# A change to a kernel

A Trainium2 kernel in raw Bass. Each change is traced through the code before it is run; then its result is given, and at the end why.

## The inputs

From the reference program:

~~~python
D_MODEL = 1024
BATCH = 1
SEQ = 256
DEPTH = 2
N_EVEN = (DEPTH + 1) // 2
N_ODD = DEPTH // 2
D_A = D_MODEL // 2
D_B = D_MODEL // 2
CONV_A = 31
CONV_B = 3
D_IN_EVEN = 2 * D_A + 3 * D_B
D_RNN = D_MODEL
RNN_BLOCK = 256
RNN_HEADS = D_RNN // RNN_BLOCK
CONV_C = 4
LRU_C = 8.0
N_EXPERTS = 16
N_EXPERT_GROUPS = 4
EXPERTS_PER_GROUP = N_EXPERTS // N_EXPERT_GROUPS
TOP_K = 2
D_EXPERT = D_MODEL
MOE_BLOCK = 128
LN_EPS = 1e-5
ALPHA = (2.0 * DEPTH) ** 0.25
BETA = (8.0 * DEPTH) ** -0.25
HEAD_DIM = 64
A_HEADS = 4
IDX_HEADS = 8
IDX_DIM = 64
DSA_TOPK_MAX = 256
DSA_IDX_SCALE = (IDX_HEADS ** -0.5) * (IDX_DIM ** -0.5)
B_HEADS = 4
MOBA_BLOCK = 256
MOBA_TOPK = 3
MOBA_Q_CHUNK = 64
C_HEADS = 8
Q_BLOCK = 128
D_FF = 2816
ROPE_THETA = 10000.0
RMS_EPS = 1e-6
A_WIDTH = A_HEADS * HEAD_DIM
B_WIDTH = B_HEADS * HEAD_DIM
C_WIDTH = C_HEADS * HEAD_DIM
MIX_WIDTH = A_WIDTH + B_WIDTH + C_WIDTH
IN_WIDTH = sum(IN_SIZES)
_drawn_inputs = setup_inputs
def setup_inputs(seed=0):
    out = dict(first_inputs(seed))
    for name, value in second_inputs(seed + 1).items():
        if name != "x":
            out[name + "_2"] = value
    return out
def setup_inputs(seed=0):
    import zlib
    import numpy as np
    out = dict(_drawn_inputs(seed))
    spreads = {}
    factors = {'even_a_ln_g': 2.682,
     'even_a_ln_b': 2.754,
     'odd_b_gate_a': 7.209,
     'odd_b_gate_x': 6.414,
     'a_q_norm_2': 6.952,
     'a_k_norm_2': 7.623,
     'b_q_norm_2': 7.714,
     'b_k_norm_2': 7.604,
     'c_q_norm_2': 6.119,
     'c_k_norm_2': 6.311}
    for name, (base, spread) in spreads.items():
        noise = np.random.default_rng([zlib.crc32(name.encode()), seed]).standard_normal(out[name].shape)
        drawn = base * np.exp(spread * noise) if base else spread * noise
        out[name] = __import__('jax').numpy.asarray(drawn.astype(out[name].dtype))
    for name, factor in factors.items():
        out[name] = (out[name] * factor).astype(out[name].dtype)
    return out
~~~

## The kernel

This version passes the check below. Parts that the changes do not touch are left out, as marked.

~~~python
from contextlib import ExitStack
import concourse.bass as bass
from concourse import mybir
ALU = mybir.AluOpType
ACT = mybir.ActivationFunctionType
AX = mybir.AxisListType.X
F32 = mybir.dt.float32
F32R = mybir.dt.float32r
I32 = mybir.dt.int32
P = 128
SEQ = 256
TB = SEQ // P
D = 1024
KC = D // P
SLOT = 2048
RAW_SLOTS = 6
SPLIT_SLOTS = 3
AHEAD = 3
DEPTH = 2
ALPHA = (2.0 * DEPTH) ** 0.25
LN_EPS = 1e-5
RMS_EPS = 1e-6
# ... lines 23 to 33 left out
CAP = 64
# ... lines 35 to 37 left out
MOE_OWN = 6
# ... lines 39 to 44 left out
D_FF = 2816
FF_COLS = 256
FF_GROUPS = D_FF // FF_COLS
FF_CHUNKS = 3 * FF_GROUPS
X_LAYERS = 5
HD = 64
IN_WIDTH = 3792
IN_COLS = 474
IN_GROUPS = IN_WIDTH // IN_COLS
AQ, AK, AV, IQ, IK, IW, BQ, BK, BV, CQ, CK, CV, CF, CG = (
    0, 256, 320, 384, 896, 960, 968, 1224, 1480, 1736, 2248, 2760, 3272, 3280)
NORM_REGIONS = ((AQ, 5), (BQ, 8), (CQ, 16))
NORM_FIRST = (0, 5, 13)
# ... lines 58 to 71 left out
C_ODD_OUT = C_GATES + 2
C_LAYERS = C_ODD_OUT + KC
C_FFN1 = 0
C_MIX_IN = C_FFN1 + FF_CHUNKS
C_MIX_OUT = C_MIX_IN + 2 * IN_GROUPS
C_FFN2 = C_MIX_OUT + KC
LAYER_CHUNKS = C_FFN2 + FF_CHUNKS
# ... lines 79 to 88 left out
        VEC_AT[_name] = _at
        _at += _rows
# ... lines 91 to 97 stand in the diff
        return self + (-n)
    def times(self, m):
        return N(self.base * m, *[(r, k * m) for r, k in self.terms])
# ... lines 101 to 116 left out
def build_program(nc, A, out):
    ctx = ExitStack()
    with ctx:
        base = (nc.sbuf_base + 63) // 64 * 64
        place = [base]
        def at(name, shape, dt=F32):
            cols = 1
            for s in shape[1:]:
                cols *= s
            t = nc.alloc_sbuf_tensor_at(name, shape, dt, offset=place[0])
            place[0] += (cols * 4 + 31) // 32 * 32
            assert place[0] <= nc.sbuf_usable_end, name
            return t
        def sem(name):
            return ctx.enter_context(nc.semaphore(name))
        raw = [at(f"raw{i}", [P, SLOT]) for i in range(RAW_SLOTS)]
        split_base = place[0]
        w_hi = [at(f"w_hi{i}", [P, SLOT], F32R) for i in range(SPLIT_SLOTS)]
        w_lo = [at(f"w_lo{i}", [P, SLOT], F32R) for i in range(SPLIT_SLOTS)]
        x = at("x", [P, TB, D])
        xt_base = place[0]
        xT_hi = at("xT_hi", [P, KC, SEQ], F32R)
        xT_lo = at("xT_lo", [P, KC, SEQ], F32R)
        ident = at("ident", [P, P])
# ... lines 141 to 143 left out
        earlier = at("earlier", [P, 4, 4])
# ... lines 145 to 147 left out
        vecs = at("vecs", [P, VEC_COLS])
# ... lines 149 to 154 left out
        rmeps = at("rmeps", [P, 1])
        onec = at("onec", [P, 1])
# ... lines 157 to 162 stand in the diff
        spt = at("spt", [P, 4, 8])
        head_gain = at("head_gain", [P, 6, HD])
        fb = at("fb", [P, C_HEADS])
        count_i = at("count_i", [P, 1], I32)
# ... lines 167 to 217 left out
        own = [at(f"moe_own{i}", [P, SLOT]) for i in range(MOE_OWN)]
# ... lines 219 to 224 left out
        xn = at("xn", [P, TB, D])
        sg = at("sg", [P, 2, 512])
        hb = at("hb", [P, 512])
        hT_hi = at("hT_hi", [P, 2, 2, SEQ], F32R)
        hT_lo = at("hT_lo", [P, 2, 2, SEQ], F32R)
        place[0] = region
        proj = at("proj", [P, TB, IN_WIDTH])
# ... lines 232 to 253 left out
        QKT_BYTES = 20 * SEQ * 4
        sq = nc.alloc_sbuf_tensor_at("sq", [P, TB, 16 * HD], F32, offset=after_qkt - QKT_BYTES)
        rt_d = nc.alloc_sbuf_tensor_at("rt_d", [P, TB, 9 * HD], F32, offset=after_qkt - QKT_BYTES + 8192)
        rt_p = nc.alloc_sbuf_tensor_at("rt_p", [P, TB, 9 * HD], F32, offset=after_qkt - QKT_BYTES + 12800)
        acc = ctx.enter_context(nc.psum_tensor("acc", [P, 4, 512], F32))
        W = ctx.enter_context(nc.psum_tensor("W", [P, 4, 512], F32))
        landed = [sem(f"landed{i}") for i in range(RAW_SLOTS)]
        hi_ready = sem("hi_ready")
        lo_ready = sem("lo_ready")
        used = sem("used")
# ... lines 264 to 270 left out
        xt_ps, xt_hi_s, xt_lo_s = sem("xt_ps"), sem("xt_hi_s"), sem("xt_lo_s")
        tm_act, tm_dve = sem("tm_act"), sem("tm_dve")
# ... lines 273 to 275 left out
        x_ready = sem("x_ready")
        ev = {n: sem("ev_" + n) for n in ("pad", "sig", "a", "bx", "tp", "tr", "product", "summed", "conv", "back", "mv", "std", "an", "an_ps", "silu", "done")}
        od = {n: sem("od_" + n) for n in ("pad", "tp", "tr", "xc", "hi", "lo", "gates", "ri", "nla", "exp", "m2", "sqrt", "h", "out_hi", "done", "sp", "sp2")}
        rt = {n: sem("rt_" + n) for n in ("logitsT", "logits_sb", "logits", "max", "exp", "chosen", "ranks", "counts", "ready")}
# ... lines 280 to 286 stand in the diff
        ov = [{n: sem(f"ov{i}_" + n) for n in ("landed", "free", "tensor", "scalar", "vector")} for i in range(DEPTH)]
        stored = sem("stored")
        block = ctx.enter_context(nc.Block())
        def slot_of(c):
            return c.base % RAW_SLOTS
        def split_slot(c):
            return c.base % SPLIT_SLOTS
# ... lines 294 to 305 left out
        def ov_done(o, step, k):
# ... lines 307 to 315 stand in the diff
            w = heads * HD
            src = proj[:, :, src_at:src_at + w].rearrange("p b (h d) -> p b h d", d=HD)
# ... lines 318 to 328 left out
        def _(sp):
# ... lines 330 to 340 left out
            def projection(c0, w, groups, n, first=0, after_moe=None):
                for j in range(first, groups):
                    for half in range(2):
                        i = 2 * j + half
                        load(c0 + i, rows(w, 512 * half, 4, n * j, n), (4, n),
                             None if after_moe is None or i >= RAW_SLOTS else (after_moe, i))
            def out_projection(c0, w, order=range(KC)):
                for i, k in enumerate(order):
                    load(c0 + i, rows(w, k * P, 1, 0, D), (1, D))
# ... lines 350 to 370 left out
            def more_rounds(layer, crowd):
                o = ov[layer]
                with crowd:
                    with sp.Fori(0, ROUNDS - 1) as r:
                        with sp.Fori(0, NE) as e:
                            for i, name in enumerate(("moe_w1", "moe_w3", "moe_w2")):
                                w = A[name][layer, bass.ds(e, 1)].rearrange("a k n -> (a k) n")
                                for kc in range(KC):
                                    sp.wait_ge(o["free"], N(KC * i + kc + 1, (r, 24 * NE), (e, 24)).v)
                                    pair = w[256 * (kc // 2):256 * (kc // 2 + 1), :].rearrange("(p k) n -> p k n", k=2)
                                    sp.dma_start(ov_raw, pair[:, kc % 2, :]).then_inc(o["landed"], 16)
            def ffn(c0, l, which):
                wg = A[f"ffn{which}_w_gate_2"][bass.ds(l, 1)].rearrange("a k n -> (a k) n")
                wu = A[f"ffn{which}_w_up_2"][bass.ds(l, 1)].rearrange("a k n -> (a k) n")
                wd = A[f"ffn{which}_w_down_2"][bass.ds(l, 1)].rearrange("a k n -> (a k) n")
                def up(w, c, j):
# ... lines 387 to 393 stand in the diff
                    load(c, src, (2, D))
# ... lines 395 to 398 left out
                for j in range(2):
# ... lines 400 to 405 left out
                    up(wu, c + 1, j + 1)
# ... lines 407 to 414 stand in the diff
                    for t in range(2):
# ... lines 416 to 427 left out
            for i, name in enumerate(("odd_w_gate_a", "odd_w_gate_x")):
                src = A[name].rearrange("a h (c p) j -> p (a h c) j", p=P)
# ... lines 430 to 436 stand in the diff
                w_out = A["w_out_2"][bass.ds(l, 1)].rearrange("a k n -> (a k) n")
# ... lines 438 to 446 stand in the diff
            def load_ln(i):
                which, layer = 1 + i % 2, i // 2
                pool.dma_start(lng[:], A[f"ln{which}_g"][layer].partition_broadcast(P)).then_inc(ln_in, 16)
# ... lines 450 to 496 left out
            layer_norm(0)
# ... lines 498 to 504 stand in the diff
                    pool.dma_start(head_gain[:, i, :], src).then_inc(mx["in"], 16)
                src = A["forget_bias_2"][bass.ds(l, 1)].rearrange("a d -> (a d)").partition_broadcast(P)
                pool.dma_start(fb[:], src).then_inc(mx["in"], 16)
# ... lines 508 to 512 left out
        def _(act):
            s = nc.scalar
            def split(c, cols=SLOT, after_moe=None):
                if after_moe is not None:
                    act.wait_ge(moe_used, MOE_LAYER * (after_moe + 1))
                act.wait_ge(landed[slot_of(c)], landed_count(c).v)
# ... lines 519 to 533 stand in the diff
                    split(c0 + (2 * j + AHEAD), n_after(c0 + (2 * j + AHEAD)))
                    act.wait_ge(used, (c0 + (2 * j + 2)).v)
                    s.activation(dst[:, 0, n * j:n * (j + 1)], W[:, (2 * j) % 4, 0:n], ACT.Copy).then_inc(tm_act, 1)
                    split(c0 + (2 * j + 1 + AHEAD), n_after(c0 + (2 * j + 1 + AHEAD)))
# ... lines 538 to 544 left out
            def layer_norm(i, c_next=None):
# ... lines 546 to 548 left out
                s.activation(std[:], mv[:, :, 1], ACT.Sqrt, bias=lneps[:]).then_inc(ln_std, 1)
# ... lines 550 to 557 stand in the diff
            projection(N(C_EVEN_IN), u_even, EVEN_IN // 512, 512)
# ... lines 559 to 599 left out
            def out_projection(c0):
                for k in range(KC):
                    split(c0 + (k + AHEAD), n_after(c0 + (k + AHEAD)) if k + AHEAD < KC else SLOT)
# ... lines 603 to 641 left out
            def more_rounds(layer):
                o = ov[layer]
                with act.Fori(0, ROUNDS - 1) as r:
                    with act.Fori(0, NE) as e:
                        k = N(0, (r, NE), (e, 1))
                        act.wait_ge(*ov_done(o, "gathered", k))
                        s.activation(xe[0][:, :, 0:CAP], W[:, 3, :].rearrange("p (k t) -> p k t", t=CAP), ACT.Copy).then_inc(o["scalar"], 1)
                        act.wait_ge(*ov_done(o, "turned", k))
                        s.activation(pickT[:], W[:, 2, 0:SEQ], ACT.Copy)
                        s.activation(gslot[:], W[:, 2, SEQ:SEQ + 1], ACT.Copy)
                        act.drain().then_inc(o["scalar"], 1)
                        act.wait_ge(o["free"], (k.times(24) + (KC + 1)).v)
                        s.activation(gated[:], W[:, 0, :], ACT.Silu).then_inc(o["scalar"], 1)
                        act.wait_ge(o["free"], (k.times(24) + (3 * KC + 1)).v)
                        s.activation(Y[:], W[:, 2, :], ACT.Copy, scale=gslot[:]).then_inc(o["scalar"], 1)
# ... lines 657 to 698 left out
            tail(N(C_ODD_OUT), 2)
# ... lines 700 to 716 stand in the diff
                    s.activation(sg[:, parity, :], W[:, 2 * parity, :], ACT.Silu).then_inc(ff["sg"], 1)
                split(c0 + 3)
# ... lines 719 to 727 left out
                for t in range(2):
                    for k in range(3):
                        i = 2 + 3 * (FF_GROUPS - 3 + t) + k
                        if i + AHEAD < FF_CHUNKS or not last:
# ... lines 732 to 747 stand in the diff
                        heads = slice(NORM_FIRST[r], NORM_FIRST[r] + n)
                        if j == NORM_GROUP[r] + 1:
                            act.wait_ge(mx["ss"], (lay.times(3) + (r + 1)).v)
# ... lines 751 to 776 left out
                for u in range(8):
# ... lines 778 to 780 left out
                    for h in range(4):
                        s.activation(Sb[:, u % 2, h, 0:n], Sb[:, u % 2, h, 0:n], ACT.Exp, bias=amax[:, u, h:h + 1],
                                     accum_out=asum[:, u, h:h + 1])
                    act.drain().then_inc(mx["p"], 1)
                    act.wait_ge(mx["t"], (lay.times(8) + (u + 1)).v)
# ... lines 786 to 806 stand in the diff
            v = nc.vector
            def rest(c, cols=SLOT):
                dve.wait_ge(hi_ready, (c + 1).v)
                v.tensor_tensor(w_lo[split_slot(c)][:, 0:cols], raw[slot_of(c)][:, 0:cols],
                                w_hi[split_slot(c)][:, 0:cols].bitcast(F32), ALU.subtract).then_inc(lo_ready, 1)
            def n_after(c):
                for a in (C_EVEN_OUT, C_ODD_OUT):
# ... lines 814 to 831 stand in the diff
                    rest(c0 + (2 * j + AHEAD), n_after(c0 + (2 * j + AHEAD)))
                    dve.wait_ge(used, (c0 + (2 * j + 2)).v)
                    v.tensor_copy(dst[:, 1, n * j:n * (j + 1)], W[:, (2 * j + 1) % 4, 0:n]).then_inc(tm_dve, 1)
                    rest(c0 + (2 * j + 1 + AHEAD), n_after(c0 + (2 * j + 1 + AHEAD)))
# ... lines 836 to 838 left out
            def layer_norm(i, ready, count):
# ... lines 840 to 865 left out
                v.drain()
# ... lines 867 to 872 stand in the diff
            v.memset(rmeps[:], RMS_EPS)
            v.memset(onec[:], 1.0)
# ... lines 875 to 1112 left out
            remainder(1, "out_hi", "done")
            tail(N(C_ODD_OUT), 2)
# ... lines 1115 to 1137 stand in the diff
                    dve.wait_ge(ff["sg"], n.v)
                    v.tensor_tensor(hb[:], W[:, 2 * parity + 1, :], sg[:, parity, :], ALU.mult)
                    v.drain().then_inc(ff["h"], 1)
                    hi, lo = (t[:, parity].rearrange("p a t -> p (a t)") for t in (hT_hi, hT_lo))
# ... lines 1142 to 1155 left out
                for t in range(2):
                    for k in range(3):
                        i = 2 + 3 * (FF_GROUPS - 3 + t) + k
                        if i + AHEAD < FF_CHUNKS or not last:
# ... lines 1160 to 1166 stand in the diff
                def head_sums(r):
                    n = NORM_REGIONS[r][1]
# ... lines 1169 to 1190 left out
                for j in range(IN_GROUPS):
# ... lines 1192 to 1195 left out
                            v.tensor_scalar(head_gain[:, i, :], head_gain[:, i, :], QK_SCALE, None, ALU.mult)
                    for r in range(3):
# ... lines 1198 to 1204 stand in the diff
                        dve.wait_ge(tm_act, N(9 + j, (l, IN_GROUPS)).v)
# ... lines 1206 to 1273 left out
                for u in range(8):
# ... lines 1275 to 1289 left out
                    if u < 6:
                        best_keys(u // 3, *((0, 3), (3, 6), (6, 8))[u % 3])
                        if u % 3 == 2:
# ... lines 1293 to 1317 stand in the diff
            def transposes(call, src, waits, first=None):
                def turn(q, b):
                    for kk in range(2):
                        k = 2 * q + kk
                        last = t.transpose(W[:, q, kk * SEQ + b * P:kk * SEQ + (b + 1) * P], src[:, b, k * P:(k + 1) * P], ident[:])
                    return last
                if first is not None:
                    pe.wait_ge(*first)
                    for q in range(4):
                        turn(q, 0)
                for sm, n in waits:
                    pe.wait_ge(sm, n)
                for q in range(4):
                    if first is None:
                        turn(q, 0)
# ... lines 1333 to 1345 stand in the diff
                        if half == 0 and j >= 2:
                            pe.wait_ge(tm_act, (before + (j - 1)).v)
                            pe.wait_ge(tm_dve, (before + (j - 1)).v)
                        hi, lo = w_hi[split_slot(c)], w_lo[split_slot(c)]
                        for k in range(4):
# ... lines 1351 to 1353 left out
                            for b in range(TB):
                                tok = slice(b * P, (b + 1) * P)
# ... lines 1356 to 1382 stand in the diff
            pe.wait_ge(consts, 1)
# ... lines 1384 to 1566 left out
            for h in range(RNN_HEADS):
                if h % 2 == 0:
                    pe.wait_ge(od["lo"], h // 2 + 1)
                for jc in range(2):
# ... lines 1571 to 1573 left out
                    for part, c in enumerate((ga, gx)):
                        for ic in range(2):
                            cols = slice((2 * h + ic) * 256 + jc * P, (2 * h + ic) * 256 + (jc + 1) * P)
                            last = exact(W[:, i % 4, part * SEQ:(part + 1) * SEQ], w_hi[split_slot(c)][:, cols], w_lo[split_slot(c)][:, cols],
                                         xT_hi[:, 2 * h + ic, :], xT_lo[:, 2 * h + ic, :], ic == 0, ic == 1)
                    last.then_inc(od["gates"], 1)
# ... lines 1580 to 1605 stand in the diff
                    up(c, 2 * (1 - j_par))
                    up(c + 1, 2 * (1 - j_par) + 1)
                    down(c + 2, j_par, n, first, False)
                group(c0 + 2, 0, h0 + 1, True)
                group(c0 + 5, 1, h0 + 2, False)
# ... lines 1611 to 1620 stand in the diff
                        pe.wait_ge(mx["qkd"], (lay + 1).times(2).v)
# ... lines 1622 to 1663 left out
                for u in range(8):
# ... lines 1665 to 1685 left out
                                            start=(kb == 0), stop=(kb == b))
# ... lines 1687 to 1703 stand in the diff
    import numpy as np
# ... lines 1705 to 1709 left out
    for name, a in {**inputs, "rope_cos": cos, "rope_sin": sin}.items():
        a = np.ascontiguousarray(a)
        arrays[f"in_{name}"] = a
        A[name] = nc.dram_tensor(f"in_{name}", a.shape, mybir.dt.from_np(a.dtype), kind="ExternalInput").ap()
# ... lines 1714 to 1717 left out
~~~

## The check

Each version is built for the chip and then run in the instruction-level simulator with its race detector on. The run must end, and the outputs must be finite and agree with the reference within bounds. A version can fail by a data race, a semaphore race, a deadlock, NaN or inf, wrong values, a read of memory that it has not written, or a refusal by the build. The simulator fills memory that was never written with NaN and refuses most reads of bytes that still belong to an earlier tile.

## Change 1, to the kernel above

~~~diff
--- before.py
+++ after.py
@@ -91,7 +91,8 @@
 VEC_COLS = _at
 class N:
     def __init__(self, base, *terms):
-        self.base, self.terms = base, terms
+        self.base = base + sum(r * k for r, k in terms if isinstance(r, int))
+        self.terms = tuple((r, k) for r, k in terms if not isinstance(r, int))
     def __add__(self, n):
         return N(self.base + n, *self.terms)
     def __sub__(self, n):
@@ -157,6 +158,7 @@
         stats = at("stats", [P, TB, 2, 6])
         mv = at("mv", [P, TB, 2])
         std = at("std", [P, TB])
+        squares = at("squares", [P, 4])
         rstd = at("rstd", [P, TB])
         nmr = at("nmr", [P, TB])
         sp8 = at("sp8", [P, 8])
@@ -280,7 +282,7 @@
         me = {n: sem("me_" + n) for n in ("pick", "ga", "xe", "pt", "pte", "sg", "h", "tr", "hT", "y", "sc")}
         moe_landed = [sem(f"moe_landed{i}") for i in range(MOE_SLOTS)]
         moe_used = sem("moe_used")
-        rm = {n: sem("rm_" + n) for n in ("ssa", "ssd", "std", "rs", "xa", "xd")}
+        rm = {n: sem("rm_" + n) for n in ("ssd", "std", "rs", "xa", "xd", "acc0", "x0", "x1a")}
         ff = {n: sem("ff_" + n) for n in ("sg", "h", "hT")}
         mx = {n: sem("mx_" + n) for n in ("in", "sq", "ss", "std", "ng", "qkp", "qkd", "dup", "qkt", "qkta", "qktd", "is", "relu",
                                           "bias", "z", "e", "ln", "nlf", "s", "sb", "p", "t", "te", "o", "at", "x", "cg", "ib")}
@@ -307,9 +309,19 @@
             engine = next(n for n, steps in OV_STEPS.items() if step in steps)
             steps = OV_STEPS[engine]
             return o[engine], (k.times(len(steps)) + (steps.index(step) + 1)).v
-        def crowded(eng, layer, later=0):
+        def crowded(eng, layer):
             eng.wait_ge(rt["ready"], layer + 1)
-            return eng.If(eng.value_load(count_i[0:1, 0:1], min_val=0, max_val=SEQ) > later * SEQ + CAP)
+            return eng.If(eng.value_load(count_i[0:1, 0:1], min_val=0, max_val=SEQ) > CAP)
+        def turned_already(call):
+            if call.base < 4:
+                return 4 * call.base
+            l, i = divmod(call.base - 4, 4)
+            return 16 + 28 * l + (0, 8, 16, 20)[i]
+        def root_count(call):
+            l, i = divmod(call.base, 3)
+            return 5 * l + (1, 3, 4)[i]
+        def turned_block(b, kc):
+            return (W, acc)[b][:, (2, 0)[b] + kc // 4, P * (kc % 4):P * (kc % 4 + 1)]
         def vec(name, i):
             return vecs[:, VEC_AT[name] + i:VEC_AT[name] + i + 1]
         def rotate(eng, src_at, dst_at, heads, scratch):
@@ -387,7 +399,7 @@
                     src = w[:, bass.ds(j * FF_COLS, FF_COLS)].rearrange("(k p) n -> p k n", p=P)
                     load(c, src, (KC, FF_COLS))
                 def first_after_moe(i):
-                    if which == 1:
+                    if which == 1 and l == 0:
                         sp.wait_ge(moe_used, raw_freed(1, i))
                 def down(c, j):
                     src = wd[bass.ds(j * FF_COLS, FF_COLS), :].rearrange("(k p) n -> p k n", p=P)
@@ -407,8 +419,8 @@
                     if j == 0:
                         first_after_moe(4)
                     down(c + 2, j)
-                    if j == 0 and which == 1:
-                        more_rounds(1, crowded(sp, 1, l))
+                    if j == 0 and which == 1 and l == 0:
+                        more_rounds(1, crowded(sp, 1))
                     if j == 0:
                         first_after_moe(5)
                 with sp.Fori(1, (FF_GROUPS - 1) // 2) as i:
@@ -430,7 +442,7 @@
                 load(N(C_GATES + i), src, (8, 256))
             out_projection(N(C_ODD_OUT), A["odd_w_out"][0])
             moe(1, C_ODD_OUT + KC, (od["done"], 2))
-            with sp.Fori(0, DEPTH) as l:
+            for l in range(DEPTH):
                 c0 = N(C_LAYERS).plus(l, LAYER_CHUNKS)
                 ffn(c0 + C_FFN1, l, 1)
                 w_in = A["w_in_2"][bass.ds(l, 1)].rearrange("a k n -> (a k) n")
@@ -438,9 +450,12 @@
                 projection(c0 + C_MIX_IN, w_in, IN_GROUPS, IN_COLS)
                 out_projection(c0 + C_MIX_OUT, w_out)
                 ffn(c0 + C_FFN2, l, 2)
+            rows_out = out.rearrange("a (b p) d -> p (a b) d", p=P)
+            sp.wait_ge(rm["x0"], 1 + 3 * DEPTH)
+            sp.dma_start(rows_out[:, 0, :], x[:, 0, :]).then_inc(stored, 16)
             sp.wait_ge(x_ready, X_LAYERS + 3 * DEPTH)
-            sp.dma_start(out.rearrange("a (b p) d -> p (a b) d", p=P), x[:]).then_inc(stored, 16)
-            sp.wait_ge(stored, 16)
+            sp.dma_start(rows_out[:, 1, :], x[:, 1, :]).then_inc(stored, 16)
+            sp.wait_ge(stored, 32)
         @block.gpsimd
         def _(pool):
             g = nc.gpsimd
@@ -498,7 +513,7 @@
             layer_norm(1)
             layer_norm(2)
             layer_norm(3)
-            with pool.Fori(0, DEPTH) as l:
+            for l in range(DEPTH):
                 pool.wait_ge(x_ready, (N(X_LAYERS - 1, (l, 3))).v)
                 for i, name in enumerate(("a_q_norm_2", "a_k_norm_2", "b_q_norm_2", "b_k_norm_2", "c_q_norm_2", "c_k_norm_2")):
                     src = A[name][bass.ds(l, 1)].rearrange("a d -> (a d)").partition_broadcast(P)
@@ -519,15 +534,15 @@
                 if c.terms or c.base >= SPLIT_SLOTS:
                     act.wait_ge(used, (c - (SPLIT_SLOTS - 1)).v)
                 s.activation(w_hi[split_slot(c)][:, 0:cols], raw[slot_of(c)][:, 0:cols], ACT.Copy).then_inc(hi_ready, 1)
-            def transposed(call, gain=None):
+            def transposed(call):
                 for q in range(4):
-                    act.wait_ge(xt_ps, (call.times(4) + (q + 1)).v)
-                    if gain is None:
-                        last = s.activation(xT_hi[:, 2 * q:2 * q + 2, :].rearrange("p a t -> p (a t)"), W[:, q, :], ACT.Copy)
-                    else:
-                        for kk in range(2):
-                            last = s.activation(xT_hi[:, 2 * q + kk, :], W[:, q, kk * SEQ:(kk + 1) * SEQ], ACT.Copy,
-                                                scale=gain(2 * q + kk))
+                    act.wait_ge(xt_ps, turned_already(call) + q + 1)
+                    s.activation(xT_hi[:, 2 * q:2 * q + 2, :].rearrange("p a t -> p (a t)"), W[:, q, :], ACT.Copy).then_inc(xt_hi_s, 1)
+            def turned(call, gain, b, pairs=range(4)):
+                for q in pairs:
+                    act.wait_ge(xt_ps, turned_already(call) + 4 * b + q + 1)
+                    for kc in (2 * q, 2 * q + 1):
+                        last = s.activation(xT_hi[:, kc, b * P:(b + 1) * P], turned_block(b, kc), ACT.Copy, scale=gain(kc))
                     last.then_inc(xt_hi_s, 1)
             def projection(c0, dst, groups, n):
                 for j in range(groups):
@@ -550,8 +565,8 @@
                 act.wait_ge(ln_rs, i + 1)
                 s.activation(x[:, 1, :], x[:, 1, :], ACT.Identity, bias=nmr[:, 1:2], scale=rstd[:, 1:2]).then_inc(ln_x1a, 1)
                 if c_next is not None:
-                    split(N(c_next + 1), after_moe=i // 2)
-                    split(N(c_next + 2), after_moe=i // 2)
+                    for k in range(1, AHEAD - 1 if c_next == C_LAYERS else AHEAD):
+                        split(N(c_next + k), after_moe=i // 2)
             transposed(N(0))
             for c in range(AHEAD):
                 split(N(c))
@@ -700,17 +715,34 @@
             layer_norm(2)
             experts(1)
             layer_norm(3, C_LAYERS)
-            def rms(call):
+            def rms(call, at0, gain):
+                own = slice(0, 512)
+                s.activation(std[:, 0:1], onec[:], ACT.Sqrt)
+                act.wait_ge(rm["x0"], (call + 1).v)
+                s.activation(xn[:, 0, own], x[:, 0, own], ACT.Square, scale=D ** -0.5, accum_out=squares[:, 0:1])
+                act.drain()
+                act.wait_ge(rm["ssd"], at0.times(2).v + 1)
+                s.activation(std[:, 0:1], squares[:, 0:1], ACT.Sqrt, bias=squares[:, 1:2]).then_inc(rm["std"], 1)
+                act.wait_ge(rm["rs"], root_count(call))
+                s.activation(xn[:, 0, :], x[:, 0, :], ACT.Copy, scale=rstd[:, 0:1]).then_inc(rm["xa"], 1)
+                act.wait_ge(rm["x1a"], (call + 1).v)
+                s.activation(xn[:, 1, own], x[:, 1, own], ACT.Square, scale=D ** -0.5, accum_out=squares[:, 2:3])
+                act.drain()
+                xt = N(call.base + call.base // 3 + 4)
+                turned(xt, gain, 0, range(2))
+                act.wait_ge(rm["ssd"], at0.times(2).v + 2)
+                s.activation(std[:, 1:2], squares[:, 2:3], ACT.Sqrt, bias=squares[:, 3:4]).then_inc(rm["std"], 1)
+                turned(xt, gain, 0, range(2, 4))
+                turned(xt, gain, 1)
+            def mean_squares(call):
                 act.wait_ge(x_ready, (call + X_LAYERS).v)
-                s.activation(xn[:, 0, :], x[:, 0, :], ACT.Square, accum_out=std[:, 0:1])
-                act.drain().then_inc(rm["ssa"], 1)
-                act.wait_ge(rm["ssd"], (call + 1).v)
-                s.activation(std[:], std[:], ACT.Sqrt, bias=rmeps[:], scale=1.0 / D).then_inc(rm["std"], 1)
-                act.wait_ge(rm["rs"], (call + 1).v)
-                s.activation(xn[:, 0, :], x[:, 0, :], ACT.Copy, scale=rstd[:, 0:1]).then_inc(rm["xa"], 1)
+                for b in range(TB):
+                    s.activation(sq[:, b, :], x[:, b, :], ACT.Square, scale=D ** -0.5, accum_out=squares[:, b:b + 1])
+                act.drain()
+                s.activation(std[:], squares[:, 0:TB], ACT.Sqrt, bias=rmeps[:]).then_inc(rm["std"], 1)
             def gain_of(name, l):
                 a = VEC_AT[name]
-                return lambda k: vecs[:, bass.ds(l * KC + (a + k), 1)]
+                return lambda k: vecs[:, l * KC + a + k:l * KC + a + k + 1]
             def ffn(c0, last):
                 def silu(parity, consumed):
                     act.wait_ge(used, consumed.v)
@@ -732,16 +764,16 @@
                             split(c0 + (i + AHEAD))
                         if k == 0:
                             silu(1 - t, c0 + (i + 1))
-                if not last:
-                    split(c0 + (FF_CHUNKS - 1 + AHEAD))
             def mixer(l, c0):
                 lay = N(0, (l, 1))
                 c = c0 + C_MIX_IN
                 for j in range(IN_GROUPS):
                     split(c + (2 * j + 3), 4 * IN_COLS if 2 * j + 3 < 16 else D)
                     act.wait_ge(used, (c + (2 * j + 2)).v)
+                    if j == 0:
+                        act.wait_ge(rm["rs"], root_count(N(1, (l, 3))))
                     s.activation(proj[:, 0, IN_COLS * j:IN_COLS * (j + 1)], W[:, (2 * j) % 4, 0:IN_COLS],
-                                 ACT.Copy).then_inc(tm_act, 1)
+                                 ACT.Copy, scale=rstd[:, 0:1]).then_inc(tm_act, 1)
                     split(c + (2 * j + 4), 4 * IN_COLS if 2 * j + 4 < 16 else D)
                     for r in range(3):
                         at0, n = NORM_REGIONS[r]
@@ -786,21 +818,23 @@
                     s.activation(PT[:, :, 0:n], acc[:, 0:b + 1, :].rearrange("p a (h k) -> p (a h) k", k=n),
                                  ACT.Copy).then_inc(mx["te"], 1)
                 transposed(N(6, (l, 4)))
-                for k in range(KC):
+                for k in range(KC - 1):
                     split(c0 + (C_MIX_OUT + k + AHEAD), D if k + AHEAD < KC else SLOT)
-            with act.Fori(0, DEPTH) as l:
+            for l in range(DEPTH):
                 c0 = N(C_LAYERS).plus(l, LAYER_CHUNKS)
-                rms(N(0, (l, 3)))
-                transposed(N(4, (l, 4)), gain_of("ffn1_norm_2", l))
+                rms(N(0, (l, 3)), N(0, (l, 2)), gain_of("ffn1_norm_2", l))
+                split(c0 + (AHEAD - 1))
                 ffn(c0 + C_FFN1, False)
-                rms(N(1, (l, 3)))
-                transposed(N(5, (l, 4)), gain_of("mix_norm_2", l))
+                for b in range(TB):
+                    turned(N(5, (l, 4)), gain_of("mix_norm_2", l), b)
+                split(c0 + (C_FFN1 + FF_CHUNKS - 1 + AHEAD))
+                mean_squares(N(1, (l, 3)))
                 mixer(l, c0)
-                rms(N(2, (l, 3)))
-                transposed(N(7, (l, 4)), gain_of("ffn2_norm_2", l))
+                rms(N(2, (l, 3)), N(1, (l, 2)), gain_of("ffn2_norm_2", l))
+                split(c0 + (C_MIX_OUT + KC - 1 + AHEAD))
                 ffn(c0 + C_FFN2, True)
-                with act.If(l < DEPTH - 1):
-                    for k in range(AHEAD):
+                if l < DEPTH - 1:
+                    for k in range(AHEAD - 1):
                         split(c0 + (LAYER_CHUNKS + k))
         @block.vector
         def _(dve):
@@ -814,18 +848,19 @@
                     if a <= c.base < a + KC:
                         return D
                 return SLOT
-            def transposed(call, gain=None):
+            def transposed(call):
                 for q in range(4):
-                    dve.wait_ge(xt_hi_s, (call.times(4) + (q + 1)).v)
+                    dve.wait_ge(xt_hi_s, turned_already(call) + q + 1)
                     hi = xT_hi[:, 2 * q:2 * q + 2, :].rearrange("p a t -> p (a t)").bitcast(F32)
                     lo = xT_lo[:, 2 * q:2 * q + 2, :].rearrange("p a t -> p (a t)")
-                    if gain is None:
-                        last = v.tensor_tensor(lo, W[:, q, :], hi, ALU.subtract)
-                    else:
-                        for kk in range(2):
-                            cols = slice(kk * SEQ, (kk + 1) * SEQ)
-                            last = v.scalar_tensor_tensor(lo[:, cols], W[:, q, cols], gain(2 * q + kk), hi[:, cols],
-                                                          ALU.mult, ALU.subtract)
+                    v.tensor_tensor(lo, W[:, q, :], hi, ALU.subtract).then_inc(xt_lo_s, 1)
+            def turned(call, gain, b, pairs=range(4)):
+                for q in pairs:
+                    dve.wait_ge(xt_hi_s, turned_already(call) + 4 * b + q + 1)
+                    for kc in (2 * q, 2 * q + 1):
+                        tok = slice(b * P, (b + 1) * P)
+                        last = v.scalar_tensor_tensor(xT_lo[:, kc, tok], turned_block(b, kc), gain(kc), xT_hi[:, kc, tok].bitcast(F32),
+                                                      ALU.mult, ALU.subtract)
                     last.then_inc(xt_lo_s, 1)
             def projection(c0, dst, groups, n):
                 for j in range(groups):
@@ -867,6 +902,9 @@
                 v.tensor_tensor(x[:, 1, 512:], x[:, 1, 512:], lnb[:, 512:], ALU.add)
                 v.drain()
                 dve.wait_ge(ln_x1, i + 1)
+                if i == 3:
+                    dve.sem_inc(rm["x0"], 1)
+                    dve.sem_inc(rm["x1a"], 1)
                 dve.sem_inc(x_ready, 1)
             v.memset(zeros[:].bitcast(F32), 0.0)
             v.memset(lneps[:], LN_EPS)
@@ -1115,23 +1153,41 @@
             layer_norm(2, used, C_ODD_OUT + KC)
             experts(1)
             layer_norm(3, me["sc"], 2 * NE)
-            def rms(call):
-                dve.wait_ge(x_ready, (call + X_LAYERS).v)
-                v.tensor_tensor_reduce(xn[:, 1, :], x[:, 1, :], x[:, 1, :], 1.0, 0.0, ALU.mult, ALU.add, std[:, 1:2])
+            def add_first(call, scale):
+                dve.wait_ge(rm["acc0"], call.v)
+                v.scalar_tensor_tensor(x[:, 0, :], acc[:, 0:2, :].rearrange("p a n -> p (a n)"), scale, x[:, 0, :], ALU.mult, ALU.add)
+                v.drain().then_inc(rm["x0"], 1)
+            def add_second(count, scale):
+                dve.wait_ge(used, count.v)
+                v.scalar_tensor_tensor(x[:, 1, 0:512], acc[:, 2, :], scale, x[:, 1, 0:512], ALU.mult, ALU.add)
+                v.drain().then_inc(rm["x1a"], 1)
+                v.scalar_tensor_tensor(x[:, 1, 512:], acc[:, 3, :], scale, x[:, 1, 512:], ALU.mult, ALU.add)
+                v.drain().then_inc(x_ready, 1)
+            def square_half(b):
+                v.tensor_tensor_reduce(xn[:, b, 512:], x[:, b, 512:], x[:, b, 512:], 1.0 / D, RMS_EPS, ALU.mult, ALU.add,
+                                       squares[:, 2 * b + 1:2 * b + 2])
                 v.drain().then_inc(rm["ssd"], 1)
-                dve.wait_ge(rm["std"], (call + 1).v)
-                v.reciprocal(rstd[:], std[:])
+            def reciprocal_root(count, blocks):
+                dve.wait_ge(rm["std"], count)
+                v.reciprocal(rstd[:, blocks], std[:, blocks])
                 v.drain().then_inc(rm["rs"], 1)
+            def rms(call, gain, second=None):
+                if second is None:
+                    dve.wait_ge(x_ready, (call + X_LAYERS).v)
+                square_half(0)
+                reciprocal_root(root_count(call), slice(0, 1))
+                if second is not None:
+                    second()
+                square_half(1)
+                xt = N(call.base + call.base // 3 + 4)
+                turned(xt, gain, 0, range(1))
+                reciprocal_root(root_count(call) + 1, slice(1, 2))
                 v.tensor_scalar(xn[:, 1, :], x[:, 1, :], rstd[:, 1:2], None, ALU.mult).then_inc(rm["xd"], 1)
-            def add_to_x(count, scale):
-                dve.wait_ge(used, count.v)
-                for b in range(TB):
-                    v.scalar_tensor_tensor(x[:, b, :], acc[:, 2 * b:2 * b + 2, :].rearrange("p a n -> p (a n)"), scale,
-                                           x[:, b, :], ALU.mult, ALU.add)
-                v.drain().then_inc(x_ready, 1)
+                turned(xt, gain, 0, range(1, 4))
+                turned(xt, gain, 1)
             def gain_of(name, l):
                 a = VEC_AT[name]
-                return lambda k: vecs[:, bass.ds(l * KC + (a + k), 1)]
+                return lambda k: vecs[:, l * KC + a + k:l * KC + a + k + 1]
             def ffn(c0, sg0, last):
                 def hidden(parity, consumed, n):
                     dve.wait_ge(used, consumed.v)
@@ -1160,7 +1216,6 @@
                             rest(c0 + (i + AHEAD))
                         if k == 1:
                             hidden(1 - t, c0 + (i + 1), sg0 + (FF_GROUPS - 1 + t))
-                add_to_x(c0 + FF_CHUNKS, 0.5)
             def mixer(l, c0):
                 lay = N(0, (l, 1))
                 c = c0 + C_MIX_IN
@@ -1198,7 +1253,8 @@
                         if j == NORM_GROUP[r] + 1:
                             head_sums(r)
                     dve.wait_ge(used, (c + (2 * j + 2)).v)
-                    v.tensor_copy(proj[:, 1, IN_COLS * j:IN_COLS * (j + 1)], W[:, (2 * j + 1) % 4, 0:IN_COLS]).then_inc(tm_dve, 1)
+                    v.tensor_scalar(proj[:, 1, IN_COLS * j:IN_COLS * (j + 1)], W[:, (2 * j + 1) % 4, 0:IN_COLS], rstd[:, 1:2], None,
+                                    ALU.mult).then_inc(tm_dve, 1)
                     rest(c + (2 * j + 4), 4 * IN_COLS if 2 * j + 4 < 16 else D)
                     if j == INDEX_GROUP + 1:
                         v.drain()
@@ -1293,25 +1349,35 @@
                             chosen_bias(u // 3)
                 finish(7)
                 transposed(N(6, (l, 4)))
-                for k in range(KC - 1):
+                for k in range(KC - 2):
                     rest(c0 + (C_MIX_OUT + k + AHEAD), D if k + AHEAD < KC else SLOT)
-                add_to_x(c0 + (C_MIX_OUT + KC), 1.0)
-            with dve.Fori(0, DEPTH) as l:
+            for l in range(DEPTH):
                 c0 = N(C_LAYERS).plus(l, LAYER_CHUNKS)
-                rms(N(0, (l, 3)))
-                rest(c0)
+                if l == 0:
+                    rms(N(0), gain_of("ffn1_norm_2", l))
+                    rest(c0)
                 rest(c0 + 1)
-                transposed(N(4, (l, 4)), gain_of("ffn1_norm_2", l))
                 rest(c0 + 2)
                 ffn(c0 + C_FFN1, N(0, (l, 2 * FF_GROUPS)), False)
-                rms(N(1, (l, 3)))
+                add_first(N(1, (l, 3)), 0.5)
+                turned(N(5, (l, 4)), gain_of("mix_norm_2", l), 0)
+                add_second(c0 + (C_FFN1 + FF_CHUNKS), 0.5)
+                turned(N(5, (l, 4)), gain_of("mix_norm_2", l), 1)
                 rest(c0 + (C_FFN1 + FF_CHUNKS - 1 + AHEAD))
-                transposed(N(5, (l, 4)), gain_of("mix_norm_2", l))
+                reciprocal_root(root_count(N(1, (l, 3))), slice(0, TB))
                 mixer(l, c0)
-                rms(N(2, (l, 3)))
+                add_first(N(2, (l, 3)), 1.0)
+                rms(N(2, (l, 3)), gain_of("ffn2_norm_2", l), lambda: add_second(c0 + (C_MIX_OUT + KC), 1.0))
+                rest(c0 + (C_MIX_OUT + KC - 2 + AHEAD))
                 rest(c0 + (C_MIX_OUT + KC - 1 + AHEAD))
-                transposed(N(7, (l, 4)), gain_of("ffn2_norm_2", l))
                 ffn(c0 + C_FFN2, N(FF_GROUPS, (l, 2 * FF_GROUPS)), True)
+                if l < DEPTH - 1:
+                    rest(c0 + LAYER_CHUNKS)
+                add_first(N(3, (l, 3)), 0.5)
+                if l < DEPTH - 1:
+                    rms(N(3, (l, 3)), gain_of("ffn1_norm_2", l + 1), lambda: add_second(c0 + LAYER_CHUNKS, 0.5))
+                else:
+                    add_second(c0 + LAYER_CHUNKS, 0.5)
         @block.tensor
         def _(pe):
             t = nc.tensor
@@ -1333,13 +1399,39 @@
                     turn(q, 1).then_inc(xt_ps, 1)
             def wait_xT(call, kc=KC - 1):
                 if kc % 2 == 0 or kc == KC - 1:
-                    pe.wait_ge(xt_lo_s, (call.times(4) + max(kc // 2 + 1, 2)).v)
+                    pe.wait_ge(xt_lo_s, turned_already(call) + max(kc // 2 + 1, 2))
+            def turn_block(call, b, src, ready):
+                pe.wait_ge(*ready)
+                for q in range(4):
+                    for kc in (2 * q, 2 * q + 1):
+                        last = t.transpose(turned_block(b, kc), src[:, b, kc * P:(kc + 1) * P], ident[:])
+                    last.then_inc(xt_ps, 1)
+            def wait_block(call, b, kc):
+                if kc % 2 == 0:
+                    pe.wait_ge(xt_lo_s, turned_already(call) + 4 * b + kc // 2 + 1)
             def exact(out, a_hi, a_lo, b_hi, b_lo, first, last):
                 t.matmul(out, a_hi, b_hi, start=first, stop=False)
                 t.matmul(out, a_hi, b_lo, start=False, stop=False)
                 return t.matmul(out, a_lo, b_hi, start=False, stop=last)
-            def projection(c0, groups, n, before, call):
-                for j in range(groups):
+            def projection(c0, groups, n, before, call, second=None):
+                if second is not None:
+                    def block(half, b):
+                        c = c0 + half
+                        pe.wait_ge(lo_ready, (c + 1).v)
+                        hi, lo = w_hi[split_slot(c)], w_lo[split_slot(c)]
+                        for k in range(4):
+                            kc = 4 * half + k
+                            wait_block(call, b, kc)
+                            tok = slice(b * P, (b + 1) * P)
+                            last = exact(W[:, b, 0:n], xT_hi[:, kc, tok], xT_lo[:, kc, tok],
+                                         hi[:, k * n:(k + 1) * n], lo[:, k * n:(k + 1) * n], kc == 0, kc == KC - 1)
+                        return last
+                    block(0, 0)
+                    second()
+                    block(1, 0)
+                    block(0, 1).then_inc(used, 1)
+                    block(1, 1).then_inc(used, 1)
+                for j in range(0 if second is None else 1, groups):
                     for half in range(2):
                         c = c0 + (2 * j + half)
                         pe.wait_ge(lo_ready, (c + 1).v)
@@ -1356,27 +1448,32 @@
                                 last = exact(W[:, (2 * j + b) % 4, 0:n], xT_hi[:, kc, tok], xT_lo[:, kc, tok],
                                              hi[:, k * n:(k + 1) * n], lo[:, k * n:(k + 1) * n], kc == 0, kc == KC - 1)
                         last.then_inc(used, 1)
-            def into_acc(c, kn, a_hi, a_lo, first, final):
+            def into_acc(c, kn, a_hi, a_lo, first, final, ends=False, midway=None):
                 pe.wait_ge(lo_ready, (c + 1).v)
                 hi, lo = w_hi[split_slot(c)], w_lo[split_slot(c)]
-                for k in range(kn):
-                    for b in range(TB):
-                        tok = slice(b * P, (b + 1) * P)
-                        st, sp_ = first and k == 0, final and k == kn - 1
-                        for n in range(2):
-                            cols = slice(k * D + 512 * n, k * D + 512 * (n + 1))
-                            t.matmul(acc[:, 2 * b + n, :], a_hi(k)[:, tok], hi[:, cols], start=st, stop=False)
-                            t.matmul(acc[:, 2 * b + n, :], a_hi(k)[:, tok], lo[:, cols], start=False, stop=False)
-                        for n in range(2):
-                            cols = slice(k * D + 512 * n, k * D + 512 * (n + 1))
-                            last = t.matmul(acc[:, 2 * b + n, :], a_lo(k)[:, tok], hi[:, cols], start=False, stop=sp_)
+                steps = [(k, b) for b in range(TB) for k in range(kn)] if final else [(k, b) for k in range(kn) for b in range(TB)]
+                for k, b in steps:
+                    tok = slice(b * P, (b + 1) * P)
+                    st, sp_ = first and k == 0, final and k == kn - 1
+                    for n in range(2):
+                        cols = slice(k * D + 512 * n, k * D + 512 * (n + 1))
+                        t.matmul(acc[:, 2 * b + n, :], a_hi(k)[:, tok], hi[:, cols], start=st, stop=False)
+                        t.matmul(acc[:, 2 * b + n, :], a_hi(k)[:, tok], lo[:, cols], start=False, stop=False)
+                    for n in range(2):
+                        cols = slice(k * D + 512 * n, k * D + 512 * (n + 1))
+                        last = t.matmul(acc[:, 2 * b + n, :], a_lo(k)[:, tok], hi[:, cols], start=False, stop=sp_)
+                    if ends and (k, b) == (kn - 1, 0):
+                        last.then_inc(rm["acc0"], 1)
+                    if midway is not None and (k, b) == (0, 1):
+                        midway()
                 last.then_inc(used, 1)
-            def out_projection(c0, halves=()):
+            def out_projection(c0, halves=(), ends=False):
                 for kc in range(KC):
                     if kc % 4 == 0:
                         for sm in halves:
                             pe.wait_ge(sm, kc // 4 + 1)
-                    into_acc(c0 + kc, 1, lambda k: xT_hi[:, kc, :], lambda k: xT_lo[:, kc, :], kc == 0, kc == KC - 1)
+                    into_acc(c0 + kc, 1, lambda k: xT_hi[:, kc, :], lambda k: xT_lo[:, kc, :], kc == 0, kc == KC - 1,
+                             ends and kc == KC - 1)
             pe.wait_ge(ident_ok, 1)
             transposes(N(0), x, ((x_ready, 1),))
             projection(N(C_EVEN_IN), EVEN_IN // 512, 512, N(0), N(0))
@@ -1580,26 +1677,39 @@
             pe.drain().then_inc(used, 2)
             out_projection(N(C_ODD_OUT), [od["done"]])
             experts(1)
-            def ffn(c0, h0, call):
-                def up(c, bank, first=False):
+            def ffn(c0, h0, call, norm_count, midway=None):
+                def up(c, bank):
                     pe.wait_ge(lo_ready, (c + 1).v)
                     hi, lo = w_hi[split_slot(c)], w_lo[split_slot(c)]
                     for f in range(2):
                         for kc in range(KC):
-                            if first and f == 0:
-                                wait_xT(call, kc)
                             cols = slice(kc * FF_COLS + f * P, kc * FF_COLS + (f + 1) * P)
                             last = exact_w(W[:, bank, f * SEQ:(f + 1) * SEQ], hi[:, cols], lo[:, cols], kc)
                     last.then_inc(used, 1)
-                def exact_w(out, hi, lo, kc):
-                    t.matmul(out, hi, xT_hi[:, kc, :], start=(kc == 0), stop=False)
-                    t.matmul(out, hi, xT_lo[:, kc, :], start=False, stop=False)
-                    return t.matmul(out, lo, xT_hi[:, kc, :], start=False, stop=(kc == KC - 1))
-                def down(c, parity, n, first, final):
+                def up_block(c, bank, b):
+                    pe.wait_ge(lo_ready, (c + 1).v)
+                    hi, lo = w_hi[split_slot(c)], w_lo[split_slot(c)]
+                    for f in range(2):
+                        for kc in range(KC):
+                            if f == 0:
+                                wait_block(call, b, kc)
+                            cols = slice(kc * FF_COLS + f * P, kc * FF_COLS + (f + 1) * P)
+                            last = exact_w(W[:, bank, f * SEQ + b * P:f * SEQ + (b + 1) * P], hi[:, cols], lo[:, cols], kc,
+                                           slice(b * P, (b + 1) * P))
+                    return last
+                def exact_w(out, hi, lo, kc, tok=slice(0, SEQ)):
+                    t.matmul(out, hi, xT_hi[:, kc, tok], start=(kc == 0), stop=False)
+                    t.matmul(out, hi, xT_lo[:, kc, tok], start=False, stop=False)
+                    return t.matmul(out, lo, xT_hi[:, kc, tok], start=False, stop=(kc == KC - 1))
+                def down(c, parity, n, first, final, midway=None):
                     pe.wait_ge(ff["hT"], n.v)
-                    into_acc(c, 2, lambda k: hT_hi[:, parity, k, :], lambda k: hT_lo[:, parity, k, :], first, final)
-                up(c0, 0, True)
-                up(c0 + 1, 1)
+                    into_acc(c, 2, lambda k: hT_hi[:, parity, k, :], lambda k: hT_lo[:, parity, k, :], first, final, final, midway)
+                turn_block(call, 0, xn, (rm["xa"], norm_count))
+                up_block(c0, 0, 0)
+                turn_block(call, 1, xn, (rm["xd"], norm_count))
+                up_block(c0 + 1, 1, 0)
+                up_block(c0, 0, 1).then_inc(used, 1)
+                up_block(c0 + 1, 1, 1).then_inc(used, 1)
                 first = True
                 def group(c, j_par, n, first):
                     pe.wait_ge(ff["h"], n.v)
@@ -1611,10 +1721,11 @@
                 with pe.Fori(0, (FF_GROUPS - 3) // 2) as i:
                     for p in range(2):
                         group((c0 + (8 + 3 * p)).plus(i, 6), p, (h0 + (3 + p)).plus(i, 2), False)
-                down(c0 + (FF_CHUNKS - 1), 0, h0 + FF_GROUPS, False, True)
+                down(c0 + (FF_CHUNKS - 1), 0, h0 + FF_GROUPS, False, True, midway)
             def mixer(l, c0):
                 lay = N(0, (l, 1))
-                projection(c0 + C_MIX_IN, IN_GROUPS, IN_COLS, N(9, (l, IN_GROUPS)), N(5, (l, 4)))
+                projection(c0 + C_MIX_IN, IN_GROUPS, IN_COLS, N(9, (l, IN_GROUPS)), N(5, (l, 4)),
+                           lambda: turn_block(N(5, (l, 4)), 1, x, (x_ready, N(X_LAYERS + 1, (l, 3)).v)))
                 pe.wait_ge(mx["dup"], (lay + 1).v)
                 for i in range(10):
                     if i == 6:
@@ -1687,17 +1798,13 @@
                     last.then_inc(mx["o"], 1)
                 transposes(N(6, (l, 4)), attn, ((mx["at"], (lay + 1).times(8).v), (mx["cg"], (lay + 1).v)))
                 wait_xT(N(6, (l, 4)))
-                out_projection(c0 + C_MIX_OUT)
-            with pe.Fori(0, DEPTH) as l:
+                out_projection(c0 + C_MIX_OUT, ends=True)
+            for l in range(DEPTH):
                 c0 = N(C_LAYERS).plus(l, LAYER_CHUNKS)
-                def norm(call):
-                    transposes(N(4 + call, (l, 4)), xn, ((rm["xd"], N(min(call, 2) + 1, (l, 3)).v),), (rm["xa"], N(min(call, 2) + 1, (l, 3)).v))
-                norm(0)
-                ffn(c0 + C_FFN1, N(0, (l, 2 * FF_GROUPS)), N(4, (l, 4)))
-                norm(1)
+                ffn(c0 + C_FFN1, N(0, (l, 2 * FF_GROUPS)), N(4, (l, 4)), 2 * l + 1,
+                    lambda: turn_block(N(5, (l, 4)), 0, x, (rm["x0"], N(2, (l, 3)).v)))
                 mixer(l, c0)
-                norm(3)
-                ffn(c0 + C_FFN2, N(FF_GROUPS, (l, 2 * FF_GROUPS)), N(7, (l, 4)))
+                ffn(c0 + C_FFN2, N(FF_GROUPS, (l, 2 * FF_GROUPS)), N(7, (l, 4)), 2 * l + 2)
 SMALL_LOADS = 4 + sum(len(names) for names in VEC_SETS)
 _OUT = (1, SEQ, D)
 def kernel(**inputs):
~~~

### Trace

1. Hunks in order.
- `N` folds integer loop values into `base`. New `squares` [P,4].
- `rm` drops `ssa` and gains `acc0`, `x0`, `x1a`.
- Helpers: `turned_already`, `root_count`, `turned_block` (block 0 in W banks 2-3, block 1 in acc banks 0-1).
- SP: Python loop over layers, `l == 0` gates, output stored in two halves. Pool: Python loop.
- ACT: `transposed` loses its gain; new `turned`, split `rms`, `mean_squares`; projection copy scaled by `rstd`; fewer early splits.
- DVE: matching `turned`, `add_first`, `add_second`, split `rms`, moved `rest` calls.
- PE: `turn_block`, `wait_block`, `up_block`, `projection(second)`, `into_acc(ends, midway)`, per-block order in `ffn`.

2. Does `turned_already` match the increments of `xt_ps`? Calls 0 to 3 give 4 each, so 16. In a layer, calls 4 and 5 give 8 each (two blocks of four), call 6 gives 4, call 7 gives 8: offsets 0, 8, 16, 20, total 28. This agrees with `16 + 28 * l + (0, 8, 16, 20)[i]`.

3. Do `std` and `rs` match `root_count`? The first norm adds 2 (values 1, 2), the mixer 1 (value 3), the third norm 2 (4, 5). The table `5 * l + (1, 3, 4)[i]` agrees. `ssd` rises 2 per split norm; ACT waits `at0.times(2).v + 1` and `+ 2` with at0 = 0, 1, 2, 3. These agree.

4. Do `x0`, `x1a` and `acc0` match? LayerNorm 3 adds 1 to `x0` and `x1a` through `sem_inc`, after `v.drain()` and `ln_x1`. `add_first(N(1))` waits acc0 >= 1, the first `ends` increment. For call 2 ACT waits `x0` >= 3: LayerNorm, ffn1, mixer. SP waits x0 >= 7 for two layers: 1 + 6. They agree.

5. Now the first norm of layer 0, engine by engine, with c0 = C_LAYERS.
DVE: `square_half(0)`, `reciprocal_root(1, ...)`, `square_half(1)`, `turned(xt, gain, 0, range(1))`, second reciprocal, the `xd` scaling, `turned(xt, gain, 0, range(1, 4))`, `turned(xt, gain, 1)`. Only after all that comes `rest(c0)`, since the code is
`if l == 0:` / `rms(N(0), ...)` / `rest(c0)`.
ACT: `xa`, squares of block 1, `turned` block 0 pairs 0-1, second root, pairs 2-3, then `turned(xt, gain, 1)`.
PE: `turn_block(call, 0, xn, (rm["xa"], 1))`, `up_block(c0, 0, 0)`, then `turn_block(call, 1, ...)`.
With call 0, xt = 0 + 0 + 4 = 4, so block 0 uses counts 17-20 and block 1 counts 21-24.

6. Can block 0 of that norm go through? PE waits xa >= 1, which ACT gives after rs >= 1. The turns raise `xt_ps` to 20. ACT and DVE follow on 17-20 and raise `xt_hi_s` and `xt_lo_s` to 20. The second root needs ssd >= 2, from `square_half(1)`, issued before DVE's first `turned`. `xd` then reaches 1. Nothing blocks here.

7. Can PE leave `up_block(c0, 0, 0)`? Its first line is `pe.wait_ge(lo_ready, (c + 1).v)`, so lo_ready >= C_LAYERS + 1. `rest(c)` is the printed writer: `...then_inc(lo_ready, 1)`, one per chunk, so this count needs `rest(c0)`. Might an unseen line have done chunk c0 earlier? In the passing code the sequence was `rms(...)`, `rest(c0)`, `rest(c0 + 1)`, so chunk c0 was first counted there, and DVE's unchanged lines cannot have counted it already without shifting every later count. The change leaves `rest(c0)` after `rms`.

8. Can DVE reach `rest(c0)`? The last part of `rms`, `turned(xt, gain, 1)`, waits xt_hi_s >= 16 + 4 + 0 + 1 = 21. Only ACT's `turned` for block 1 raises it beyond 20, and ACT waits xt_ps >= 21. PE's `turn_block(call, 1)` is the only source of that value, and it stands behind `up_block(c0, 0, 0)` in PE's stream. The cycle is: PE waits for DVE's `rest(c0)`, DVE waits for ACT's xt_hi_s 21, ACT waits for PE's xt_ps 21. The old order did not close it, because the old DVE `rms` waited on no transpose. ACT's split of c0 does not help, since `hi_ready` is not what PE waits on. No schedule escapes: each wait is in program order on its engine.

9. Is the same place sound elsewhere? For layer 1, `rest(c0 + LAYER_CHUNKS)` precedes `add_first(N(3))` and `rms(N(3))`, so the chunk is ready. Before ffn2, `range(KC - 2)` ends at k = 5, chunk C_MIX_OUT + 8 = C_FFN2, also before `rms`; chunk C_FFN2 + 1 comes after `rms`, but PE needs it only after `turn_block(call, 1)`. Only layer 0's first norm has the wrong order.

10. Is xt right for call 2? `call.base + call.base // 3 + 4` gives 2 + 0 + 4 = 6, while PE uses N(7). ACT and DVE would wait for 33-40 rather than 37-44. Call 6 has already raised both `xt_ps` and `xt_hi_s` to 36, so block 0's waits are met at once. ACT would then read W bank 2 while PE transposes into it with nothing between them. The Trainium skill's page on PSUM names two engines on one bank × quadrant as a collision. Call 5 gives 10 in place of 11, the same fault. This lies at the third norm of layer 0, behind ffn1, which step 8 never lets run.

11. Remaining places, briefly.
- `into_acc` final order is (0,0), (1,0), (0,1), (1,1): acc0 is raised at (1,0) and `midway` waits x0 after (0,1), so DVE can answer.
- In `projection(second)`, `block(0, 0)` and `block(1, 0)` need chunks FF_CHUNKS and FF_CHUNKS + 1, rested in ffn's tail loop by the index i + AHEAD; no cycle there.
- `xn[:, 1, :]` is rewritten by DVE after ACT's squares of its first half; `act.drain()` before the second `std` increment orders that.
- `turned_block(1)` takes acc banks 0-1; for call 5 PE waits x_ready, raised after `add_first`'s drain, so the old sums have been read.
- `accum_out` and bias operands are [P,1] SBUF columns, legal per partition as the Trainium skill's ScalarE page describes.

12. Weighing: two faults. The cycle of steps 7-8 is certain and lies at the first layer's first norm. The race of step 10 comes later in the same layer and cannot be reached. The run is expected to stop with PE, ACT and DVE waiting on each other.

Verdict before the run: it deadlocks (chance of passing: 3 in 100).

### Result

The version failed with a data race.

~~~text
PsumBankConflict: PSUM bank conflict (core 0): Activation READ(W) and the earlier PE WRITE(W) both use PSUM bank 6, partitions 0-31, and nothing orders them: the earlier instruction is PE instruction #3132 and engine Activation is only synchronized with PE instructions through #3130.
Prior Instruction I-10510 :  PE Matmult out=[dt.float32@W_set+1408:[[2048, 128], [1, 128]]] in=[dt.float32@ident_64_set:[[128, 128], [1, 128]], dt.float32@xn_151_set+384:[[2048, 128], [1, 128]]] start_tensor_calc=True stop_tensor_calc=True is_transpose=True tile_size=(128, 128) tile_position=(0, 0)  update:S[xt_ps]++1
Current Instruction I-2821 : ACT Activation wait:S[xt_ps]>=17 out=[dt.float32r@xT_hi_62_set:[[2048, 128], [1, 128]]] in=[dt.float32@W_set+1024:[[2048, 128], [1, 128]], 0, dt.float32@vecs_72_set+212:[[260, 128], [1, 1]], 0] func=ActivationFunctionType.Copy 
~~~

## Trying a fix

ACT reads `W_set+1024` after xt_ps>=17; PE #3132 writes `W_set+1408`. Offset 1024 is W bank 2, bank 6 in the message, and 1408 is kc = 3 there. `turned_block` puts kc 0 to 3 in one bank, but `turn_block` signals every two. Count 17 therefore covers kc 0 and 1 (ACT is synchronized through #3130), while #3132 ends pair 1. The new `turned` wait with `+ q + 1` set this off. A bank's first pair has to await its second. DVE needs the same rule on `xt_hi_s`, or it reads beside ACT. Waiting at the readers keeps the layout and covers both blocks. Behind this, steps 7 and 8 (late `rest(c0)`) and step 10 (wrong `xt`) still hold, so both are mended.

~~~diff
--- before.py
+++ after.py
@@ -541,5 +541,5 @@
             def turned(call, gain, b, pairs=range(4)):
                 for q in pairs:
-                    act.wait_ge(xt_ps, turned_already(call) + 4 * b + q + 1)
+                    act.wait_ge(xt_ps, turned_already(call) + 4 * b + (q | 1) + 1)
                     for kc in (2 * q, 2 * q + 1):
                         last = s.activation(xT_hi[:, kc, b * P:(b + 1) * P], turned_block(b, kc), ACT.Copy, scale=gain(kc))
@@ -729,5 +729,5 @@
                 s.activation(xn[:, 1, own], x[:, 1, own], ACT.Square, scale=D ** -0.5, accum_out=squares[:, 2:3])
                 act.drain()
-                xt = N(call.base + call.base // 3 + 4)
+                xt = N(call.base + (call.base + 1) // 3 + 4)
                 turned(xt, gain, 0, range(2))
                 act.wait_ge(rm["ssd"], at0.times(2).v + 2)
@@ -857,5 +857,5 @@
             def turned(call, gain, b, pairs=range(4)):
                 for q in pairs:
-                    dve.wait_ge(xt_hi_s, turned_already(call) + 4 * b + q + 1)
+                    dve.wait_ge(xt_hi_s, turned_already(call) + 4 * b + (q | 1) + 1)
                     for kc in (2 * q, 2 * q + 1):
                         tok = slice(b * P, (b + 1) * P)
@@ -1180,5 +1180,5 @@
                     second()
                 square_half(1)
-                xt = N(call.base + call.base // 3 + 4)
+                xt = N(call.base + (call.base + 1) // 3 + 4)
                 turned(xt, gain, 0, range(1))
                 reciprocal_root(root_count(call) + 1, slice(1, 2))
@@ -1355,6 +1355,6 @@
                 c0 = N(C_LAYERS).plus(l, LAYER_CHUNKS)
                 if l == 0:
+                    rest(c0)
                     rms(N(0), gain_of("ffn1_norm_2", l))
-                    rest(c0)
                 rest(c0 + 1)
                 rest(c0 + 2)
~~~

Each reader now enters a bank only after the previous engine has finished both pairs. No cycle arises: PE turns all four pairs without a pause, and ACT issues pairs 0 and 1 before its second `ssd` wait, so DVE's first `turned` is served. The `xt` values become 4, 7, 8 and 11. The early `rest(c0)` likely finds its split made in a left-out line of ACT's `layer_norm`. Unseen buffer overlaps remain the main risk. Chance of passing: 73 in 100.

The patched version passed the check.

The pass confirms that the bank-wide waits and both accompanying repairs work together; no hunk was tried alone, and the patched version was not run on a chip. The patch cures the conflict for `W` and `acc` alike. It gives up the overlap inside a bank: ACT waits for PE's second pair, and DVE for ACT's. That chunk c0's split stands in a left-out line of `layer_norm` was a guess, which the pass fits.

## Why change 1 failed

The rule is the Trainium skill's, on its PSUM page: different engines must be kept apart by bank × quadrant, not by address. The earlier kernel kept to it because `transposed` read `W[:, q, ...]`, one bank per pair, so that each count released a whole bank.

A chip would be exposed too: the page measures such overlap raising `PSUM_COLLISION`, with mostly wrong reads, even at disjoint columns.

The trace in hindsight. Step 6 is right that no wait blocks there, but it tested only counts and so passed over the fault. Step 1 had written that block 0 takes "W banks 2-3", yet no step asked how four pairs with four separate increments fit in two banks. Step 11 cleared `acc` banks 0-1 only against the old sums and missed the same sharing there.

Step 12 was false in counting two faults and in expecting the run to end in a deadlock, since the conflict precedes `up_block(c0, 0, 0)`. The cycle of steps 7-8 follows from the printed lines and from step 7's inference that no left-out line already counts chunk c0, but it was never reached by a run; the patched version removes it by placing `rest(c0)` before `rms`. Step 10's finding that `xt` is wrong is also sound arithmetic that no run reached; the patched version uses `(call.base + 1) // 3`. Step 10 cited the bank rule but applied it only there.

To carry over. When a change repacks PSUM tiles that are released piece by piece, check that no two engines can be in one bank × quadrant at the same time, two readers included. The counts may stay finer than a bank, as they do in the patch, but each engine's wait must cover all that the other engine still does in that bank × quadrant, not only the columns wanted.
